# A change to a kernel

A Trainium2 kernel in raw Bass. Each change is traced through the code before it is run; then its result is given, and at the end why.

## The inputs

From the reference program:

~~~python
D_MODEL = 1024
BATCH = 1
SEQ = 512
DEPTH = 1
CHUNK = 64
D_MIX = D_MODEL
GM_GROUPS = 8
GM_GROUP_DIM = 64
GM_WIDTH = GM_GROUPS * GM_GROUP_DIM
GM_BLOCK = 128
DN_HEADS = 4
DN_HEAD_DIM = 128
DN_WIDTH = DN_HEADS * DN_HEAD_DIM
DN_CONV = 4
D_IN = 2 * GM_WIDTH + 4 * DN_WIDTH + 2 * DN_HEADS
D_FF = 2816
EPS = 1e-6
N_META = 16
BLOCK = 128
PAD = BLOCK - N_META
HEAD_DIM = 64
SB_HEADS = 8
SB_WIDTH = SB_HEADS * HEAD_DIM
SWA_Q_HEADS = 16
SWA_KV_HEADS = 2
SWA_GROUP = SWA_Q_HEADS // SWA_KV_HEADS
SWA_WIDTH = SWA_Q_HEADS * HEAD_DIM
SWA_KV_WIDTH = SWA_KV_HEADS * HEAD_DIM
WINDOW = 128
ROPE_THETA = 10000.0
RMS_EPS = 1e-6
SPLITS = (SB_WIDTH, SB_WIDTH, SB_WIDTH, SWA_WIDTH, SWA_KV_WIDTH, SWA_KV_WIDTH, SB_WIDTH, SWA_WIDTH, D_MODEL, D_MODEL)
IN_COLS = sum(SPLITS)
_drawn_inputs = setup_inputs
def setup_inputs(seed=0):
    out = dict(first_inputs(seed))
    for name, value in second_inputs(seed + 1).items():
        if name != "x":
            out[name + "_2"] = value
    return out
def setup_inputs(seed=0):
    import zlib
    import numpy as np
    out = dict(_drawn_inputs(seed))
    spreads = {}
    factors = {'gm_ln_g': 3.445,
     'gm_ln_b': 8.0,
     'dn_norm': 3.304,
     'ffn2_norm': 3.352,
     'norm_gain_2': 8.0,
     'attn_sinks_2': 8.0,
     'final_norm_gain_2': 2.702}
    for name, (base, spread) in spreads.items():
        noise = np.random.default_rng([zlib.crc32(name.encode()), seed]).standard_normal(out[name].shape)
        drawn = base * np.exp(spread * noise) if base else spread * noise
        out[name] = __import__('jax').numpy.asarray(drawn.astype(out[name].dtype))
    for name, factor in factors.items():
        out[name] = (out[name] * factor).astype(out[name].dtype)
    return out
~~~

## The kernel

This version passes the check below. Parts that the changes do not touch are left out, as marked.

~~~python
from contextlib import ExitStack
import numpy as np
import concourse.bass as bass
from concourse import mybir
P = 128
F32 = mybir.dt.float32
F32R = mybir.dt.float32r
ALU = mybir.AluOpType
ACT = mybir.ActivationFunctionType
AX_X = mybir.AxisListType.X
T = 512
D = 1024
KD = D // P
TT = T // P
FF = 2816
FP = FF // (2 * P)
SLAB = 2048
SC = SLAB // KD
META = 16
TM = META + T
CH = 64
NC = T // CH
H = 4
LEVELS = 6
GG = 8
HD = 64
# ... lines 27 to 31 left out
N_MIX = N_FFN1 + 3 * FP
# ... lines 33 to 39 left out
N_SLABS = N_OUT2 + 4
def constants():
    i, j = np.arange(P)[:, None], np.arange(P)[None, :]
    same = i // CH == j // CH
# ... lines 44 to 52 left out
    half = HD // 2
# ... lines 54 to 70 left out
def program(nc, a, out):
    with ExitStack() as ctx:
        sem = lambda name: ctx.enter_context(nc.semaphore(name))
        cursor = [(nc.sbuf_base + 31) // 32 * 32]
        def sb(name, shape, dt=F32):
            t = nc.alloc_sbuf_tensor_at(name, shape, dt, offset=cursor[0])
            cursor[0] += (4 * int(np.prod(shape[1:])) + 31) // 32 * 32
            return t
# ... lines 79 to 93 left out
        rtok = sb("rtok", [P, TT])
        sq = sb("sq", [P, 2, T])
        smalls_at = cursor[0]
        sumsq = sb("sumsq", [P, TM])
        gs = sb("gs", [P, 2, T])
        hf = sb("hf", [P, 2, T])
# ... lines 100 to 113 left out
        cumT, same, half0, half1 = (mixm[:, n] for n in range(4))
# ... lines 115 to 120 left out
        ya = sb("ya", [P, 4, T])
# ... lines 122 to 128 left out
        vb = sb("vb", [P, H, T])
# ... lines 130 to 141 left out
        S = sb("S", [P, 2, T])
        vtok_at = cursor[0]
        vtok = sb("vtok", [P, TT, T])
# ... lines 145 to 163 left out
        yh = lambda k: ya_hi[:, k] if k < 4 else yb_hi[:, k - 4]
# ... lines 165 to 167 left out
        s_e, s_beta, s_a, s_t, s_g, s_ea = (sm[:, n] for n in range(6))
# ... lines 169 to 175 left out
        Qs = sb("Qs", [P, 4, T])
        Ks = sb("Ks", [P, 4, TM])
        Vs = sb("Vs", [P, TT, T])
# ... lines 179 to 183 left out
        Vw = sb("Vw", [P, TT, P])
        Vwm = sb("Vwm", [META, P])
        attm = sb("attm", [P, 1408])
        scan_mask, neg_diag, win_mask, meta_mask = attm[:, 0:512], attm[:, 512:640], attm[:, 640:896], attm[:, 896:1408]
# ... lines 188 to 192 left out
        cosT, sinT = ropec[:, 5 * P:5 * P + TM], ropec[:, 5 * P + TM:]
        kraw = sb("kraw", [P, TM])
        cursor[0] = work_at
# ... lines 196 to 201 stand in the diff
        cursor[0] = region
        g_lowt = sb("g_lowt", [P, 12, T])
# ... lines 204 to 209 left out
        assert cursor[0] <= nc.sbuf_usable_end
# ... lines 211 to 213 left out
        ost = sb("ost", [P, TT, D])
        gain_row = sb("gain_row", [P, D])
        gt = lambda t: g_lowt[:, t] if t < 12 else g_hight[:, t - 12]
        banks = [ctx.enter_context(nc.psum_tensor(f"bank{i}", [P, 512], F32)) for i in range(8)]
# ... lines 218 to 223 left out
        x_loaded = [sem(f"x_loaded{t}") for t in range(TT)]
        consts, hvec_in, rows_in, row0_in = sem("consts"), sem("hvec_in"), sem("rows_in"), sem("row0_in")
        slab_loaded = [sem("slab_loaded0"), sem("slab_loaded1")]
        hi_done, split_done = sem("hi_done"), sem("split_done")
        eighths = sem("eighths")
        xT_mm, x_ready, cols_ready = sem("xT_mm"), sem("x_ready"), sem("cols_ready")
        sq_done, acc_done, stat_mm, ln_done, rstd_done = (
            sem(s) for s in ("sq_done", "acc_done", "stat_mm", "ln_done", "rstd_done"))
        xhi_done, xlo_done, gain_done = sem("xhi_done"), sem("xlo_done"), sem("gain_done")
        rt_mm, rt_done, r4_st, r4_ln, f_done = sem("rt_mm"), sem("rt_done"), sem("r4_st"), sem("r4_ln"), sem("f_done")
        meta_act, meta_dve, meta_mm, meta_loaded = sem("meta_act"), sem("meta_dve"), sem("meta_mm"), sem("meta_loaded")
        out_done = sem("out_done")
        f_gate, f_up, f_silu, f_mul, f_hi, f_lo = (sem(s) for s in ("f_gate", "f_up", "f_silu", "f_mul", "f_hi", "f_lo"))
        mix_in, lnc_in = sem("mix_in"), sem("lnc_in")
        rw_done, conv_step, conv_done, qkv_done = sem("rw_done"), sem("conv_step"), sem("conv_done"), sem("qkv_done")
        ba_split, ba_mm, act_sm, dve_sm, cum_mm = sem("ba_split"), sem("ba_mm"), sem("act_sm"), sem("dve_sm"), sem("cum_mm")
        ws_mm, ws_done = sem("ws_mm"), sem("ws_done")
        l2sq, l2mm, l2rn, l2n, va_done = sem("l2sq"), sem("l2mm"), sem("l2rn"), sem("l2n"), sem("va_done")
        r_mm, kq_mm, kt_mm, vt_mm = sem("r_mm"), sem("kq_mm"), sem("kt_mm"), sem("vt_mm")
        rs_done, er_done, exp_done = sem("rs_done"), sem("er_done"), sem("exp_done")
        arg_done, at_done, qd_done, l_done, tok_done, vb_done = (
            sem(s) for s in ("arg_done", "at_done", "qd_done", "l_done", "tok_done", "vb_done"))
        ln_st, ln_act, ln_app = sem("ln_st"), sem("ln_act"), sem("ln_app")
        m_done, t_init, z_mm0, pp_mm, pp_copy, zt_mm, z_sub, t_sub = (
            sem(s) for s in ("m_done", "t_init", "z_mm0", "pp_mm", "pp_copy", "zt_mm", "z_sub", "t_sub"))
        nw_mm, nw_done, sgu_mm, ya_done = sem("nw_mm"), sem("nw_done"), sem("sgu_mm"), sem("ya_done")
        fz_ev = sem("fz_ev")
        vn_mm, vn_done, su_mm, s_done, o_mm, f_ev, ya_mul = (
            sem(s) for s in ("vn_mm", "vn_done", "su_mm", "s_done", "o_mm", "f_ev", "ya_mul"))
        ob_done, ob_sq, ob_mm, ob_rn, ob_nrm, yb_done, y_hi, y_lo = (
            sem(s) for s in ("ob_done", "ob_sq", "ob_mm", "ob_rn", "ob_nrm", "yb_done", "y_hi", "y_lo"))
        att_in, kr_mm, kr_st, kr_done, rot_mm, rp_st, rope_done = (
            sem(s) for s in ("att_in", "kr_mm", "kr_st", "kr_done", "rot_mm", "rp_st", "rope_done"))
        zm_mm, am_st, gm_st, z_mm, a_st, d_st, g_done, w_done, x_mm, e_done, pv_mm = (
            sem(s) for s in ("zm_mm", "am_st", "gm_st", "z_mm", "a_st", "d_st", "g_done", "w_done", "x_mm", "e_done", "pv_mm"))
        tm_done, wm_done, xm_mm, em_done, pvm_mm, o1_done, f2_ev = (
            sem(s) for s in ("tm_done", "wm_done", "xm_mm", "em_done", "pvm_mm", "o1_done", "f2_ev"))
        zsilu, bz_done = sem("zsilu"), sem("bz_done")
        z2_mm, s_st, s2_done, p2_done, n_st, pn_done, x2_mm, e2_done, pv2_mm, o2_done = (
# ... lines 263 to 269 stand in the diff
            return banks[(4 if s < 2 else 0) + t][:, SC * (s % 2):SC * (s % 2) + SC]
        def gain(q, d):
# ... lines 272 to 277 left out
        vwf = gs[:].rearrange("p a b -> p (a b)")[:, 0:TM]
        w3 = lambda u: (gs[:, 0], gs[:, 1], hf[:, 0])[u % 3]
        block = ctx.enter_context(nc.Block())
        @block.sync
        def _(sp):
# ... lines 283 to 287 left out
            def ffn(n0, wg, wu, wd):
# ... lines 289 to 291 left out
                if n0:
                    load(n0, g[:, :, 0:SC])
                load(n0 + 1, u[:, :, 0:SC])
                with sp.Fori(1, FP) as i:
                    load(n0 + 2 * i, g[:, :, bass.ds(i * SC, SC)], n0 % 2)
                    load(n0 + 2 * i + 1, u[:, :, bass.ds(i * SC, SC)], (n0 + 1) % 2)
# ... lines 298 to 343 left out
            for t in range(TT):
                sp.wait_ge(ost_v, 2 * t + 2)
                sp.dma_start(ov[t], ost[:, t]).then_inc(out_done, 16)
            sp.wait_ge(out_done, 16 * TT)
        @block.gpsimd
        def _(pool):
            parts = pool.alloc_register("high_parts")
            def split(n, slot, loads):
                pool.wait_ge(slab_loaded[slot], 16 * loads)
                if not isinstance(n, int) or n >= 2:
                    pool.wait_ge(eighths, 8 * (n - 1))
                done = n + 1
                if not isinstance(n, int):
                    pool.reg_add(parts, parts, 1)
                    done = parts
                nc.gpsimd.tensor_scalar(w_hi[:, slot], raw[:, slot], 1.0, 0.0, ALU.mult, ALU.add).then_inc(hi_done, 1)
                pool.wait_ge(hi_done, done)
                nc.gpsimd.tensor_tensor(w_lo[:, slot], raw[:, slot], w_hi[:, slot].bitcast(F32), ALU.subtract).then_inc(split_done, 1)
            pool.wait_ge(split_done, 1)
            split(1, 1, 1)
            def slabs(n0, n1):
                pool.reg_mov(parts, n0)
# ... lines 366 to 375 stand in the diff
                if h >= 2:
                    pool.wait_ge(at_done, h - 1)
# ... lines 378 to 383 stand in the diff
            for t in range(TT):
                nc.gpsimd.tensor_scalar(vtok[:, t], vtok[:, t], mv[:, t, 0:1], rln[:, t:t + 1], ALU.subtract, ALU.mult).then_inc(ln_app, 1)
            for step, op in ((0, ALU.mult), (1, ALU.add)):
# ... lines 387 to 394 stand in the diff
            A = nc.scalar.activation
            def high(q, d):
                act.wait_ge(x_ready, 8 * q + d + 1)
                nc.scalar.mul(xn_hi[:, d, META:TM], xT[:, d], gain(q, d)).then_inc(xhi_done, 1)
            def square(q, d):
                if 8 * q + d >= 2:
                    act.wait_ge(acc_done, 8 * q + d - 1)
                A(sq[:, d % 2], xT[:, d], ACT.Square).then_inc(sq_done, 1)
            def root(q):
                act.preload_act_table_set("natural_log_exp_and_others")
                act.wait_ge(stat_mm, q + 1)
                A(rstd[:], banks[4][:], ACT.Ln, bias=epsc, scale=1.0 / D).then_inc(ln_done, 1)
                act.wait_ge(ln_done, q + 1)
                A(rstd[:], rstd[:], ACT.Exp, scale=-0.5).then_inc(rstd_done, 1)
# ... lines 409 to 413 left out
            def ffn(base):
                def pair(i, guard):
                    for f in range(2):
                        act.wait_ge(f_gate, base + 2 * i + f + 1)
                        A(gs[:, f], gs[:, f], ACT.Silu).then_inc(f_silu, 1)
                    for f in range(2):
                        act.wait_ge(f_mul, base + 2 * i + f + 1)
                        dst = h_hi[:, bass.ds(2 * i + f, 1), :] if guard else h_hi[:, f:f + 1, :]
                        nc.scalar.copy(dst.rearrange("p a t -> p (a t)"), hf[:, f]).then_inc(f_hi, 1)
                pair(0, False)
                if base == 0:
                    act.wait_ge(meta_dve, 2)
                    nc.scalar.copy(xn_hi[:, :, 0:META], meta_f[:]).then_inc(meta_act, 1)
# ... lines 427 to 457 left out
            for j in range(12):
                if j == 8:
# ... lines 460 to 463 left out
                    A(hp(s_e), ba[:, 0:4], ACT.Exp, scale=-1.0).then_inc(act_sm, 1)
                    act.wait_ge(dve_sm, 2)
                    A(s_t, s_a, ACT.Abs).then_inc(act_sm, 1)
                    act.wait_ge(act_sm, 2)
                    A(s_t, s_t, ACT.Exp, scale=-1.0).then_inc(act_sm, 1)
                    act.wait_ge(act_sm, 3)
                    A(s_t, s_t, ACT.Ln, bias=1.0).then_inc(act_sm, 1)
                    A(s_ea[:, 0:4], hvec[:, 1], ACT.Exp).then_inc(act_sm, 1)
                    act.wait_ge(dve_sm, 7)
                    A(s_eg, s_c[:, 0], ACT.Exp).then_inc(act_sm, 1)
                    act.wait_ge(dve_sm, 9)
                    A(s_kd, s_kd, ACT.Exp).then_inc(act_sm, 1)
                    A(egl[:], s_c[:, 2:4], ACT.Exp).then_inc(act_sm, 1)
                    def l2_root(i):
# ... lines 478 to 480 left out
                        A(gs[:, i % 2], banks[4 + i % 2][:], ACT.Ln, bias=epsc).then_inc(l2rn, 1)
                        act.wait_ge(l2rn, 2 * i + 1)
                        A(gs[:, i % 2], gs[:, i % 2], ACT.Exp, scale=-0.5).then_inc(l2rn, 1)
                    for i in range(9):
                        if i < 8:
                            act.wait_ge(qkv_done, i + 1)
                            if i >= 2:
                                act.wait_ge(l2mm, i - 1)
                            A(sq[:, i % 2], qkv[:, i], ACT.Square).then_inc(l2sq, 1)
                        if i:
                            l2_root(i - 1)
# ... lines 492 to 503 stand in the diff
                    act.wait_ge(arg_done, 2 * h)
                    act.wait_ge(er_done, h)
                else:
                    act.wait_ge(l2n, 8)
                nc.scalar.copy(gs[:, 0], banks[2][:]).then_inc(rs_done, 1)
# ... lines 509 to 511 left out
                A(gs[:, 1], gs[:, 0], ACT.Exp).then_inc(er_done, 1)
                for part, bias in ((0, s_ngc), (1, s_c[:, 0])):
                    act.wait_ge(arg_done, 2 * h + part + 1)
                    for p in range(4):
# ... lines 516 to 521 stand in the diff
                    A(rln[:], mv[:, :, 1], ACT.Ln, bias=epsc).then_inc(ln_act, 1)
                    act.wait_ge(ln_act, 1)
                    A(rln[:], rln[:], ACT.Exp, scale=-0.5).then_inc(ln_act, 1)
                for level in range(1, LEVELS):
                    for hh in range(2):
# ... lines 527 to 529 left out
                            act.wait_ge(zt_mm, n - 1)
                        nc.scalar.copy(Pp[:, hh], banks[hh][:]).then_inc(pp_copy, 1)
            for h in range(H):
# ... lines 533 to 545 stand in the diff
                    act.wait_ge(ob_done, h + 1)
                    if h >= 2:
                        act.wait_ge(ob_mm, h - 1)
                    A(sq[:, h % 2], vb[:, h], ACT.Square).then_inc(ob_sq, 1)
                if h:
# ... lines 551 to 554 left out
                    A(gs[:, e % 2], banks[4 + e % 2][:], ACT.Ln, bias=epsc, scale=1.0 / P).then_inc(ob_rn, 1)
                    act.wait_ge(ob_rn, 2 * e + 1)
                    A(gs[:, e % 2], gs[:, e % 2], ACT.Exp, scale=-0.5).then_inc(ob_rn, 1)
            for h in range(H):
                act.wait_ge(yb_done, h + 1)
                nc.scalar.copy(yh(4 + h), vb[:, h]).then_inc(y_hi, 1)
            norm(2)
            ffn(2 * FP)
            for d in range(KD):
                high(3, d)
                act.wait_ge(acc_done, 24 + 2 * d)
                A(sq[:, 0], xT[:, d], ACT.Square).then_inc(sq_done, 1)
                A(sq[:, 1], xT[:, d], ACT.Square, scale=cols[:, V_FIN1 + d:V_FIN1 + d + 1]).then_inc(sq_done, 1)
            root(3)
            act.wait_ge(r4_st, 2)
            A(gs[:, 1], gs[:, 1], ACT.Ln, bias=epsc, scale=1.0 / D).then_inc(r4_ln, 1)
            act.wait_ge(r4_ln, 1)
            A(gs[:, 1], gs[:, 1], ACT.Exp, scale=-0.5).then_inc(r4_ln, 1)
            act.wait_ge(rt_done, 2)
            for s in range(2):
                for t in range(TT):
                    if t % 2 == 0:
                        act.wait_ge(eighths, 8 * (N_P2 + 4 + s) + 2 * t + 4)
                    nc.scalar.mul(Vs[:, t, s * SC:(s + 1) * SC], banks[4 + t // 2][:, SC * (t % 2):SC * (t % 2) + SC], rtok[:, t:t + 1]).then_inc(pt_ev, 1)
                nc.scalar.copy(Vm[:, s * SC:(s + 1) * SC], banks[6][0:META, 0:SC]).then_inc(pt_ev, 1)
            act.wait_ge(vw_mm, 2)
# ... lines 581 to 594 stand in the diff
                    n = (u % 4 + 1) * P
                    act.wait_ge(z_mm, u + 1)
                    if u >= 2:
                        act.wait_ge(g_done, u - 1)
                    A(sq[:, u % 2, 0:n], banks[u % 2][:, 0:n], ACT.Abs).then_inc(a_st, 1)
                    act.wait_ge(a_st, 3 * u + 1)
                    A(sq[:, u % 2, 0:n], sq[:, u % 2, 0:n], ACT.Exp, scale=-1.0).then_inc(a_st, 1)
                    act.wait_ge(a_st, 3 * u + 2)
                    A(sq[:, u % 2, 0:n], sq[:, u % 2, 0:n], ACT.Ln, bias=1.0).then_inc(a_st, 1)
                u = step - 1
                if 0 <= u < 32:
                    n = (u % 4 + 1) * P
                    act.wait_ge(g_done, u + 1)
                    A(w3(u)[:, 0:n], w3(u)[:, 0:n], ACT.Exp).then_inc(w_done, 1)
                    if u % 4 == 3:
                        h = u // 4
                        act.wait_ge(tm_done, h + 1)
                        A(wm[:, h % 2], wm[:, h % 2], ACT.Exp).then_inc(wm_done, 1)
                u = step - 2
                if 0 <= u < 32:
# ... lines 615 to 618 left out
                    nc.scalar.copy(wT[:, u % 2, 0:n], banks[2 + u % 2][:, 0:n]).then_inc(e_done, 1)
                    if u % 4 == 3:
# ... lines 621 to 624 left out
                        nc.scalar.copy(wTm[:], banks[5][0:META, :]).then_inc(em_done, 1)
# ... lines 626 to 688 left out
        def _(dve):
# ... lines 690 to 717 left out
            def ffn(base, n0, q):
                def pair(i, guard):
# ... lines 720 to 858 left out
            for g in range(2):
                for hh in range(2):
# ... lines 861 to 866 left out
                    V.tensor_tensor(quarters(Tm[:, hh]), over4(ident), quarters(Mm[:, hh]), ALU.subtract).then_inc(t_init, 1)
                for hh in range(2):
                    h = 2 * g + hh
                    dve.wait_ge(z_mm0, h + 1)
                    V.tensor_tensor(quarters(Z[:, h]), over4(ident), quarters(banks[2 + hh][:]), ALU.subtract).then_inc(z_sub, 1)
                for level in range(LEVELS):
# ... lines 873 to 880 left out
                    for hh in range(2 if level else 0):
# ... lines 882 to 885 left out
                            dve.wait_ge(z_sub, g * 2 * LEVELS + hh + 1)
                        V.tensor_tensor(Z[:, h], Z[:, h], banks[2 + hh][:], ALU.subtract).then_inc(z_sub, 1)
# ... lines 888 to 894 stand in the diff
                        dve.wait_ge(ln_st, 4)
                        for t in range(TT):
                            V.bn_aggr(mv[:, t], st6[:, t]).then_inc(ln_st, 1)
            for m in range(4):
                dve.wait_ge(sgu_mm, m + 1)
                V.tensor_tensor(quarters(ya[:, m]), quarters(banks[m][:]), over4(bs[:, m]), ALU.add).then_inc(ya_done, 1)
            def ya_low(m):
                dve.wait_ge(y_hi, m + 1)
                V.tensor_tensor(yl(m), ya[:, m], yh(m).bitcast(F32), ALU.subtract).then_inc(y_lo, 1)
            for c in range(NC):
                r = slice(CH * (c % 2), CH * (c % 2) + CH)
                dve.wait_ge(vn_mm, c + 1)
                V.tensor_copy(vnew[r], banks[4][r]).then_inc(vn_done, 1)
                if c < NC - 1:
# ... lines 909 to 911 left out
                    else:
                        dve.wait_ge(s_done, c)
                        for h in range(H):
                            hc = slice(h * P, (h + 1) * P)
                            ins = V.scalar_tensor_tensor(out=S[:, (c + 1) % 2, hc], in0=S[:, c % 2, hc],
                                                         scalar=egl[:, c % 2, 4 * h + c // 2:4 * h + c // 2 + 1], in1=banks[5][:, hc],
                                                         op0=ALU.mult, op1=ALU.add)
                        ins.then_inc(s_done, 1)
                if 1 <= c <= 4:
                    dve.wait_ge(f_ev, c)
                    dve.wait_ge(ya_done, c)
# ... lines 923 to 936 stand in the diff
                                       op0=ALU.mult, op1=ALU.mult).then_inc(ob_nrm, 1)
                dve.wait_ge(ob_nrm, h + 1)
                dve.wait_ge(f_ev, 4 + h + 1)
                V.tensor_tensor(vb[:, h], vb[:, h], zT[:, h], ALU.mult).then_inc(yb_done, 1)
            for h in range(H):
                dve.wait_ge(y_hi, 4 + h + 1)
                dve.wait_ge(yb_done, h + 1)
                V.tensor_tensor(yl(4 + h), vb[:, h], yh(4 + h).bitcast(F32), ALU.subtract).then_inc(y_lo, 1)
            for m in range(KD + 1):
                if m < KD:
                    dve.wait_ge(eighths, 8 * N_OUT1 + 4 * m + 4)
                    V.tensor_tensor(xT[:, m], xT[:, m], banks[m % 4][:], ALU.add).then_inc(x_ready, 1)
# ... lines 949 to 952 left out
            V.tensor_tensor(gs[:, 1], banks[5][:], rstd[:], ALU.mult).then_inc(r4_st, 1)
            dve.wait_ge(r4_st, 1)
            V.tensor_tensor(gs[:, 1], gs[:, 1], rstd[:], ALU.mult).then_inc(r4_st, 1)
            V.memset(factor[:, 0:META], 1.0).then_inc(f_done, 1)
            dve.wait_ge(r4_ln, 2)
            V.tensor_tensor(factor_t, rstd[:], gs[:, 1], ALU.mult).then_inc(f_done, 1)
            dve.wait_ge(f_done, 2)
            for j in range(4):
                dve.wait_ge(eighths, 8 * N_P2 + 4 * j + 4)
                V.scalar_tensor_tensor(out=Qs[:, j], in0=banks[j][:], scalar=0.125, in1=factor_t, op0=ALU.mult, op1=ALU.mult).then_inc(pq_ev, 1)
                if j == 0:
                    token_factor(2)
            for j in range(6):
                dst = Ks[:, j] if j < 4 else kraw[:] if j == 4 else vwf
                dve.wait_ge(eighths, 8 * (N_P2 + 2) + 4 * j + 4 if j < 4 else 8 * (N_P2 + 6) + 4 * (j - 4) + 4)
# ... lines 968 to 976 left out
            def rope_k(g):
# ... lines 978 to 981 left out
                for half in range(2):
                    hc = slice(264 * half, 264 * half + 264)
                    V.tensor_tensor(hf[:, half, 0:264], banks[(5, 7)[half]][:, 0:264], sinT[:, hc], ALU.mult).then_inc(kr_st, 1)
                    V.tensor_tensor(Kw[:, g, hc], banks[2 + half][:, 0:264], cosT[:, hc], ALU.mult).then_inc(kr_st, 1)
                for half in range(2):
                    hc = slice(264 * half, 264 * half + 264)
                    dve.wait_ge(kr_st, 4 * g + 2 * half + 2)
                    V.tensor_tensor(Kw[:, g, hc], Kw[:, g, hc], hf[:, half, 0:264], ALU.add).then_inc(kr_done, 1)
            def q_ev(j):
                dve.wait_ge(eighths, 8 * (N_P2 + 7) + 4 * j + 4)
# ... lines 992 to 994 left out
                else:
                    dve.wait_ge(vw_mm, 2)
                V.scalar_tensor_tensor(out=gs[:, j % 2], in0=banks[j % 2][:], scalar=0.125, in1=factor_t, op0=ALU.mult, op1=ALU.mult).then_inc(pq_ev, 1)
            rope_k(0)
            q_ev(0)
            for j in range(8):
# ... lines 1001 to 1003 left out
                dve.wait_ge(pq_ev, 16 + j + 1)
# ... lines 1005 to 1008 left out
                V.tensor_tensor(hf[:, j % 2], banks[(6, 4)[j % 2]][:], sinT[:, META:], ALU.mult).then_inc(rp_st, 1)
                V.tensor_tensor(Qw[:, j], gs[:, j % 2], cosT[:, META:], ALU.mult).then_inc(rp_st, 1)
                dve.wait_ge(rp_st, 2 * j + 2)
                V.tensor_tensor(Qw[:, j], Qw[:, j], hf[:, j % 2], ALU.add).then_inc(rope_done, 1)
                if j == 0:
                    rope_k(1)
# ... lines 1015 to 1032 stand in the diff
                    bank = banks[u % 2]
                    dve.wait_ge(a_st, 3 * u + 3)
                    if u >= 1:
                        dve.wait_ge(d_st, 4 * u)
                    V.scalar_tensor_tensor(out=hf[:, 1, 0:n], in0=bank[:, 0:n], scalar=0.0, in1=sq[:, u % 2, 0:n], op0=ALU.max, op1=ALU.add).then_inc(d_st, 1)
# ... lines 1038 to 1041 left out
                    V.tensor_tensor_scan(w[:, ::-1], hf[:, 1, 0:n][:, ::-1], scan_mask[:, T - n:T][:, ::-1], 0.0, ALU.add, ALU.mult).then_inc(d_st, 1)
# ... lines 1043 to 1045 left out
                    V.tensor_tensor(w, bank[:, 0:n], w, ALU.subtract).then_inc(d_st, 1)
                    dve.wait_ge(d_st, 4 * u + 4)
                    V.tensor_tensor(w[:, n - P:n], w[:, n - P:n], neg_diag, ALU.add).then_inc(g_done, 1)
                    if u % 4 == 3:
# ... lines 1050 to 1056 stand in the diff
                if u >= 10 and u % 8 == 2:
                    j = (u - 10) // 8
                    dve.wait_ge(pvm_mm, 2 * j + 2)
                    V.tensor_copy(Qs[:, j], banks[4][:]).then_inc(o1_done, 1)
            V.tensor_scalar(tiny[:, 32:48], sinks[:], -1.0, None, ALU.mult).then_inc(s_st, 1)
            for j in range(4):
                dve.wait_ge(zsilu, j + 1)
                dve.wait_ge(o1_done, j + 1)
                V.tensor_tensor(zs[:, j], zs[:, j], Qs[:, j], ALU.mult).then_inc(bz_done, 1)
            for step in range(32 + 4):
                v = step
                if v < 32:
# ... lines 1069 to 1076 left out
                    elif v == 0:
                        dve.wait_ge(x_mm, 32)
                    V.tensor_tensor(s2, b2, win_mask[:, o:].unsqueeze(1).to_broadcast([P, 2, 256 - o]), ALU.add).then_inc(s_st, 1)
# ... lines 1080 to 1087 left out
                    V.tensor_tensor(tiny[:, c + 4:c + 6], tiny[:, c + 2:c + 4], tiny[:, 32 + 2 * j:34 + 2 * j], ALU.subtract).then_inc(s2_done, 1)
# ... lines 1089 to 1147 left out
        def _(pe):
# ... lines 1149 to 1184 left out
            def ffn(base, n0, q):
                def pair(i, first):
# ... lines 1187 to 1240 left out
            pe.wait_ge(x_loaded[TT - 1], 16)
            for d in range(KD - 1):
                turn(TT - 1, d, True)
            pe.wait_ge(cols_ready, 1)
            for t in range(TT):
                turn(t, KD - 1, t == TT - 1)
# ... lines 1247 to 1254 left out
            def lengths(i0):
                for i in range(i0, min(i0 + 2, 8)):
                    pe.wait_ge(l2sq, i + 1)
                    if i < 2:
                        pe.wait_ge(dve_sm, 7)
                    else:
                        pe.wait_ge(l2rn, 2 * i - 3)
                    mm1(banks[4 + i % 2][:], ones, sq[:, i % 2], start=True, stop=True).then_inc(l2mm, 1)
            for j in range(12):
                n, f = N_MIX + j // 2, j % 2
# ... lines 1265 to 1268 left out
                if j >= 4:
                    pe.wait_ge(rw_done, j - 3)
# ... lines 1271 to 1276 stand in the diff
                if j >= 9:
                    lengths(4 * j - 36)
# ... lines 1279 to 1287 left out
                if j == 3:
                    pe.wait_ge(ba_split, 4)
                    for k in range(KD):
                        c = slice(8 * k, 8 * k + P)
                        ins = three(banks[4][:], wba_hi[:, c], wba_lo[:, c], xn_hi[:, k, META:TM], xn_lo[:, k, META:TM], k == 0, k == KD - 1)
                    ins.then_inc(ba_mm, 1)
                if j == 6:
                    pe.wait_ge(dve_sm, 1)
# ... lines 1296 to 1306 stand in the diff
                    w = slice(k * SC, (k + 1) * SC)
                    o = bank[:, c0:c0 + SC]
                    mm1(o, xn_hi[:, k, c], w_hi[:, n % 2, w], start=k == 0, stop=False)
                    mm1(o, xn_hi[:, k, c], w_lo[:, n % 2, w], start=False, stop=False)
# ... lines 1311 to 1336 stand in the diff
                    ins = nc.tensor.transpose(banks[6][:, c], vT(h)[:, c], ident)
                ins.then_inc(vt_mm, 1)
                if h:
                    pe.wait_ge(l_done, h)
                for c in pair:
                    ins = mm1(banks[3][:, c], kT(h)[:, c], kT(h)[:, c], start=True, stop=True)
# ... lines 1343 to 1348 stand in the diff
                    pe.wait_ge(m_done, g * LEVELS * 2 + hh + 1)
                    if g:
                        pe.wait_ge(z_sub, 2 * LEVELS - 1 + hh)
                    for c in pair:
                        ins = nc.tensor.transpose(banks[2 + hh][:, c], Mm[:, hh, c], ident)
                    ins.then_inc(z_mm0, 1)
                for level in range(1, LEVELS):
                    last = level == LEVELS - 1
                    for hh in range(2):
# ... lines 1358 to 1363 left out
                        for c in pair:
                            ins = mm1(banks[hh][:, c], Mm[:, hh, c], Z[:, h, c], start=True, stop=True)
                        ins.then_inc(pp_mm, 1)
                    for hh in range(2):
# ... lines 1368 to 1372 left out
                        elif g:
# ... lines 1374 to 1377 left out
                        for c in pair:
# ... lines 1379 to 1515 left out
            def rotate_q(j):
                pe.wait_ge(pq_ev, 16 + j + 1)
# ... lines 1518 to 1521 left out
                mm1(banks[(6, 4)[j % 2]][:], rot_q, gs[:, j % 2], start=True, stop=True).then_inc(rot_mm, 1)
            pe.wait_ge(pq_ev, 16)
# ... lines 1524 to 1526 left out
            for j in range(8):
                if j >= 2:
                    pe.wait_ge(pq_ev, 16 + j - 1)
# ... lines 1530 to 1537 left out
            def gate_steps(count):
                for i in range(gate_at[0], gate_at[0] + count):
# ... lines 1540 to 1542 left out
                            pe.wait_ge(f2_ev, t - 1)
                        else:
                            pe.wait_ge(rope_done, 8)
# ... lines 1546 to 1558 stand in the diff
                    h, t = u // 4, u % 4
                    r, j, n = slice(HD * (h % 2), HD * (h % 2) + HD), h // 2, (t + 1) * P
                    if u >= 2:
                        pe.wait_ge(g_done, u - 1)
                    else:
                        pe.wait_ge(pq_ev, 24)
                    mm1(banks[u % 2][:, 0:n], Qs[r, j, t * P:(t + 1) * P], Ks[r, j, META:META + n], start=True, stop=True).then_inc(z_mm, 1)
                    gate_steps(1)
                u = step - 2
                if 0 <= u < 32:
# ... lines 1569 to 1575 left out
                    if t == 3:
# ... lines 1577 to 1579 left out
                        for b in range(TT):
                            ins = nc.tensor.transpose(banks[5][0:META, b * P:(b + 1) * P], wm[:, h % 2, b * META:(b + 1) * META], ident)
# ... lines 1582 to 1585 left out
                if 0 <= u < 32:
                    h, t = u // 4, u % 4
                    r, hc = slice(HD * (h % 2), HD * (h % 2) + HD), slice(HD * h, HD * h + HD)
# ... lines 1589 to 1718 left out
~~~

## The check

Each version is built for the chip and then run in the instruction-level simulator with its race detector on. The run must end, and the outputs must be finite and agree with the reference within bounds. A version can fail by a data race, a semaphore race, a deadlock, NaN or inf, wrong values, a read of memory that it has not written, or a refusal by the build. The simulator fills memory that was never written with NaN and refuses most reads of bytes that still belong to an earlier tile.

## Change 1, to the kernel above

~~~diff
--- before.py
+++ after.py
@@ -196,6 +196,7 @@
         wT = sb("wT", [P, 2, T])
         argm = sb("argm", [P, T])
         ctok = sb("ctok", [P, 32])
+        kblk = sb("kblk", [P, 4, 2 * META])
         wm = sb("wm", [P, 2, HD])
         wTm = sb("wTm", [META, T])
         assert cursor[0] <= nc.sbuf_usable_end
@@ -263,7 +264,7 @@
             sem(s) for s in ("z2_mm", "s_st", "s2_done", "p2_done", "n_st", "pn_done", "x2_mm", "e2_done", "pv2_mm", "o2_done"))
         a_hi, a_lo, sb_ev, sw_st, mg_done, mghi_done, mglo_done = (
             sem(s) for s in ("a_hi", "a_lo", "sb_ev", "sw_st", "mg_done", "mghi_done", "mglo_done"))
-        vw_mm = sem("vw_mm")
+        vw_mm, vg_done, kb_done = sem("vw_mm"), sem("vg_done"), sem("kb_done")
         pq_ev, pt_ev, th_done = sem("pq_ev"), sem("pt_ev"), sem("th_done")
         fsq_done, fsum_done, fln_done, ost_v = sem("fsq_done"), sem("fsum_done"), sem("fln_done"), sem("ost_v")
         def out_bank(s, t):
@@ -366,10 +367,10 @@
                 with pool.Fori(n0 // 2, n1 // 2) as i:
                     split(2 * i, 0, i + 1)
                     split(2 * i + 1, 1, i + 1)
-            last_before = N_MIX + 9
-            assert N_SLABS % 2 and last_before % 2 == 0
-            slabs(2, last_before)
-            split(last_before, 0, last_before // 2 + 1)
+            n = N_MIX + 7
+            assert N_SLABS % 2 and n % 2 == 0
+            slabs(2, n)
+            split(n, 0, n // 2 + 1)
             for h in range(H):
                 e = (sq, hf)[h % 2]
                 pool.wait_ge(rs_done, h + 1)
@@ -378,6 +379,9 @@
                     pool.wait_ge(l_done, h - 1)
                 nc.gpsimd.tensor_tensor(quarters(e[:, 0]), quarters(gs[:, 0]), over4(neg_incl), ALU.add).then_inc(arg_done, 1)
                 nc.gpsimd.tensor_tensor(quarters(e[:, 1]), over4(neg_strict), quarters(gs[:, 0]), ALU.subtract).then_inc(arg_done, 1)
+                if h == 1:
+                    split(n + 1, 1, n // 2 + 1)
+            split(n + 2, 0, n // 2 + 2)
             pool.wait_ge(ln_act, 2)
             pool.wait_ge(ln_st, 8)
             pool.wait_ge(lnc_in, 32)
@@ -387,8 +391,8 @@
                 for t in range(TT):
                     pool.wait_ge(ln_app, 4 * step + t + 1)
                     nc.gpsimd.tensor_tensor(vtok[:, t], vtok[:, t], lnc[:, step], op).then_inc(ln_app, 1)
-            split(last_before + 1, 1, last_before // 2 + 1)
-            slabs(last_before + 2, N_SLABS - 1)
+            split(n + 3, 1, n // 2 + 2)
+            slabs(n + 4, N_SLABS - 1)
             split(N_SLABS - 1, 0, N_SLABS // 2 + 1)
         @block.scalar
         def _(act):
@@ -492,12 +496,12 @@
                     act.preload_act_table(ACT.Silu)
                 act.wait_ge(conv_done, j + 1)
                 A(qkv[:, j], hf[:, j % 2], ACT.Silu).then_inc(qkv_done, 1)
-            for b in range(4):
-                act.wait_ge(eighths, 8 * (N_MIX + 6) + 4 * b + 4)
-                for t in range(2 * (b % 2), 2 * (b % 2) + 2):
-                    A(vtok[:, t, (b // 2) * SC:(b // 2 + 1) * SC], banks[(6, 7, 0, 1)[b]][:, (t % 2) * SC:(t % 2 + 1) * SC],
-                      ACT.Gelu_apprx_tanh, scale=rtok[:, t:t + 1]).then_inc(va_done, 1)
             act.preload_act_table_set("natural_log_exp_and_others")
+            def gate_ev(j):
+                t = j % 4
+                act.wait_ge(eighths, 8 * (N_MIX + 6) + 2 * j + 2)
+                nc.scalar.mul(vtok[:, t, (j // 4) * SC:(j // 4 + 1) * SC], banks[(7, 0, 1, 7)[j // 2]][:, (j % 2) * SC:(j % 2 + 1) * SC],
+                              rtok[:, t:t + 1]).then_inc(va_done, 1)
             for h in range(H):
                 act.wait_ge(r_mm, h + 1)
                 if h:
@@ -516,6 +520,11 @@
                         e = (sq, hf)[h % 2][:, part, p * P:(p + 1) * P]
                         A(e, e, ACT.Exp,
                           bias=bias[:, 4 * h + p:4 * h + p + 1]).then_inc(exp_done, 1)
+                for j in ((0, 1), (2, 3), (4,), (5, 6, 7))[h]:
+                    gate_ev(j)
+            act.wait_ge(va_done, 8)
+            for t in range(TT):
+                A(vtok[:, t], vtok[:, t], ACT.Gelu_apprx_tanh).then_inc(vg_done, 1)
             for g in range(2):
                 if g:
                     act.wait_ge(ln_st, 8)
@@ -533,13 +542,14 @@
                 act.wait_ge(nw_mm, h + 1)
                 nc.scalar.mul(kb[:, h], banks[6 + h % 2][:], -1.0).then_inc(nw_done, 1)
             for c in range(NC):
+                if c >= 4:
+                    act.wait_ge(ya_mul, 4)
+                    nc.scalar.copy(yh(c - 4), ya[:, c - 4]).then_inc(y_hi, 1)
                 act.wait_ge(fz_ev, c + 1)
                 if c < 4:
                     A(gs[:, c % 2], gs[:, c % 2], ACT.Gelu_apprx_tanh).then_inc(f_ev, 1)
                 else:
                     A(zT[:, c - 4], zT[:, c - 4], ACT.Silu).then_inc(f_ev, 1)
-                    act.wait_ge(ya_mul, 4)
-                    nc.scalar.copy(yh(c - 4), ya[:, c - 4]).then_inc(y_hi, 1)
             act.preload_act_table_set("natural_log_exp_and_others")
             for h in range(H + 1):
                 if h < H:
@@ -581,14 +591,13 @@
             nc.scalar.copy(Vw[:].rearrange("p a b -> p (a b)"), banks[4][:]).then_inc(pt_ev, 1)
             nc.scalar.copy(Vwm[:], banks[6][0:META, 0:P]).then_inc(pt_ev, 1)
             act.preload_act_table_set("natural_log_exp_and_others")
-            for half in range(2):
-                act.wait_ge(zm_mm, half + 1)
-                A(sq[:, 0, 256 * half:256 * half + 256], banks[2 + half][:, 0:256], ACT.Abs).then_inc(am_st, 1)
+            act.wait_ge(zm_mm, 1)
+            A(sq[:, 0], banks[2][:], ACT.Abs).then_inc(am_st, 1)
+            act.wait_ge(am_st, 1)
+            A(sq[:, 0], sq[:, 0], ACT.Exp, scale=-1.0).then_inc(am_st, 1)
             act.wait_ge(am_st, 2)
-            A(sq[:, 0], sq[:, 0], ACT.Exp, scale=-1.0).then_inc(am_st, 1)
-            act.wait_ge(am_st, 3)
             A(sq[:, 0], sq[:, 0], ACT.Ln, bias=1.0).then_inc(am_st, 1)
-            act.wait_ge(gm_st, 2)
+            act.wait_ge(gm_st, 1)
             for step in range(32 + 3):
                 u = step
                 if u < 32:
@@ -888,7 +897,7 @@
                         if level < LEVELS - 1:
                             V.tensor_tensor(Tm[:, hh], Tm[:, hh], banks[4 + hh][:], ALU.subtract).then_inc(t_sub, 1)
                     if g == 0 and level in (2, 3):
-                        dve.wait_ge(va_done, 8)
+                        dve.wait_ge(vg_done, TT)
                         for t in range(2 * level - 4, 2 * level - 2):
                             V.bn_stats(st6[:, t], vtok[:, t]).then_inc(ln_st, 1)
                     if g == 0 and level == 4:
@@ -923,14 +932,15 @@
                     V.tensor_tensor(ya[:, c - 1], ya[:, c - 1], gs[:, (c - 1) % 2], ALU.mult).then_inc(ya_mul, 1)
                 if c > 4:
                     ya_low(c - 5)
+                if c == NC - 1:
+                    ya_low(3)
+                    dve.wait_ge(o_mm, NC)
+                    for h in range(H):
+                        V.tensor_copy(vb[:, h], banks[h][:]).then_inc(ob_done, 1)
                 dve.wait_ge(eighths, 8 * (N_MIX + 8) + 4 * c + 4)
                 if 2 <= c < 4:
                     dve.wait_ge(ya_mul, c - 1)
                 V.tensor_tensor(gs[:, c % 2] if c < 4 else zT[:, c - 4], banks[6 + c % 2][:], rstd[:], ALU.mult).then_inc(fz_ev, 1)
-            dve.wait_ge(o_mm, NC)
-            for h in range(H):
-                V.tensor_copy(vb[:, h], banks[h][:]).then_inc(ob_done, 1)
-            ya_low(3)
             for h in range(H):
                 dve.wait_ge(ob_rn, 2 * h + 2)
                 V.scalar_tensor_tensor(out=vb[:, h], in0=vb[:, h], scalar=cols[:, V_DN:V_DN + 1], in1=gs[:, h % 2],
@@ -1015,18 +1025,20 @@
             def gate_ev(t):
                 dve.wait_ge(eighths, 8 * (N_P2 + 11) + 4 * t + 4)
                 V.tensor_tensor(zs[:, t] if t < 12 else gt(t - 12), banks[6 + t % 2][:], factor_t, ALU.mult).then_inc(f2_ev, 1)
-            dve.wait_ge(am_st, 4)
+            V.memset(kblk[:], 0.0).then_inc(kb_done, 1)
+            dve.wait_ge(kb_done, 1)
+            dve.wait_ge(pq_ev, 12)
+            for half in range(2):
+                r = slice(HD * half, HD * half + HD)
+                V.tensor_copy(kblk[r, :, META * half:META * half + META], Ks[r, :, 0:META]).then_inc(kb_done, 1)
+            dve.wait_ge(am_st, 3)
             dve.wait_ge(rope_done, 8)
-            for half in range(2):
-                c = slice(256 * half, 256 * half + 256)
-                V.scalar_tensor_tensor(out=hf[:, 0, c], in0=banks[2 + half][:, 0:256], scalar=0.0, in1=sq[:, 0, c], op0=ALU.max, op1=ALU.add).then_inc(gm_st, 1)
+            V.scalar_tensor_tensor(out=hf[:, 0], in0=banks[2][:], scalar=0.0, in1=sq[:, 0], op0=ALU.max, op1=ALU.add).then_inc(gm_st, 1)
+            dve.wait_ge(gm_st, 1)
+            V.tensor_tensor_scan(gs[:, 0, ::-1], meta_mask[:, ::-1], hf[:, 0, ::-1], 0.0, ALU.mult, ALU.add).then_inc(gm_st, 1)
             dve.wait_ge(gm_st, 2)
-            V.tensor_tensor_scan(gs[:, 0, ::-1], meta_mask[:, ::-1], hf[:, 0, ::-1], 0.0, ALU.mult, ALU.add).then_inc(gm_st, 1)
+            V.tensor_tensor(argm[:], banks[2][:], gs[:, 0], ALU.subtract).then_inc(gm_st, 1)
             dve.wait_ge(gm_st, 3)
-            for half in range(2):
-                c = slice(256 * half, 256 * half + 256)
-                V.tensor_tensor(argm[:, c], banks[2 + half][:, 0:256], gs[:, 0, c], ALU.subtract).then_inc(gm_st, 1)
-            dve.wait_ge(gm_st, 5)
             for u in range(32 + 4):
                 if u < 32:
                     n = (u % 4 + 1) * P
@@ -1050,7 +1062,7 @@
                         h = u // 4
                         if h >= 2:
                             dve.wait_ge(xm_mm, h - 1)
-                        V.tensor_tensor(wm[:, h % 2].rearrange("p (a b) -> p a b", a=4), argm[:, 256 * (h % 2) + 64 * (h // 2):256 * (h % 2) + 64 * (h // 2) + 64].rearrange("p (a b) -> p a b", a=4),
+                        V.tensor_tensor(wm[:, h % 2].rearrange("p (a b) -> p a b", a=4), argm[:].rearrange("p (j t h m) -> p j h t m", j=4, t=4, h=2)[:, h // 2, h % 2],
                                         ctok[:, 4 * h:4 * h + 4].unsqueeze(2).to_broadcast([P, 4, META]), ALU.subtract).then_inc(tm_done, 1)
                 if u < 32 and (3 * u + 3) // 8 > 3 * u // 8:
                     gate_ev(3 * u // 8)
@@ -1271,6 +1283,11 @@
                 else:
                     pe.wait_ge(x_ready, 8 + 5 + j)
                 feature_steps(n, f, 0, 4, banks[j % 4])
+                if j == 9:
+                    pe.wait_ge(dve_sm, 6)
+                    for i, w in enumerate((cumT, same, half0, half1)):
+                        ins = mm1(banks[5][:, 16 * i:16 * i + 16], w, s_g, start=True, stop=True)
+                    ins.then_inc(cum_mm, 1)
                 if j >= 10:
                     lengths(4 * j - 38)
                 feature_steps(n, f, 4, KD, banks[j % 4])
@@ -1296,11 +1313,6 @@
                     for t in range(TT):
                         ins = nc.tensor.transpose(banks[5][:, 8 * t:8 * t + 8], baf[:, t * P:(t + 1) * P], ident[0:8, 0:8])
                     ins.then_inc(ba_mm, 1)
-                if j == 8:
-                    pe.wait_ge(dve_sm, 6)
-                    for n, w in enumerate((cumT, same, half0, half1)):
-                        ins = mm1(banks[5][:, 16 * n:16 * n + 16], w, s_g, start=True, stop=True)
-                    ins.then_inc(cum_mm, 1)
             def token_tile(n, t, bank, c0):
                 c = slice(META + t * P, META + (t + 1) * P)
                 for k in range(KD):
@@ -1311,26 +1323,32 @@
                     ins = mm1(o, xn_lo[:, k, c], w_hi[:, n % 2, w], start=False, stop=k == KD - 1)
                     if k % 4 == 3:
                         ins.then_inc(eighths, 1)
-            for j in range(8):
+            def gate_tile(j):
                 n, t = N_MIX + 6 + j // 4, j % 4
                 if t == 0:
                     pe.wait_ge(split_done, n + 1)
-                    pe.wait_ge(ws_done, 2) if j == 0 else pe.wait_ge(rw_done, 12)
-                token_tile(n, t, banks[(6, 7, 0, 1)[j // 2]], SC * (j % 2))
+                if j == 0:
+                    pe.wait_ge(ws_done, 2)
+                elif j == 6:
+                    pe.wait_ge(va_done, 2)
+                token_tile(n, t, banks[(7, 0, 1, 7)[j // 2]], SC * (j % 2))
+            pair = [slice(p * P, (p + 1) * P) for p in range(4)]
+            gate_tile(0)
+            gate_tile(1)
             pe.wait_ge(l2n, 8)
-            pe.wait_ge(va_done, 4)
+            pe.wait_ge(rw_done, 12)
             for h in range(H):
                 if h:
                     pe.wait_ge(rs_done, h)
                 for p in range(4):
                     ins = mm1(banks[2][:, p * P:(p + 1) * P], s_g[:, 4 * h + p:4 * h + p + 1].to_broadcast([P, P]), cumT, start=True, stop=True)
                 ins.then_inc(r_mm, 1)
-                pair = [slice(p * P, (p + 1) * P) for p in range(4)]
                 if h:
                     pe.wait_ge(tok_done, 2 * h)
                 for c in pair:
                     ins = nc.tensor.transpose(banks[5][:, c], kT(h)[:, c], ident)
                 ins.then_inc(kt_mm, 1)
+                pe.wait_ge(qkv_done, 8 + h + 1)
                 if h:
                     pe.wait_ge(vb_done, h)
                 for c in pair:
@@ -1343,6 +1361,9 @@
                 for c in pair:
                     ins = mm1(banks[4][:, c], kT(h)[:, c], qT(h)[:, c], start=True, stop=True)
                 ins.then_inc(kq_mm, 1)
+                for j in ((2, 3), (4,), (5,), (6, 7))[h]:
+                    gate_tile(j)
+            pe.wait_ge(va_done, 8)
             for g in range(2):
                 for hh in range(2):
                     h = 2 * g + hh
@@ -1546,13 +1567,11 @@
                     feature_steps(N_P2 + 11 + t // 2, t % 2, k, k + 1, banks[6 + t % 2])
                 gate_at[0] += count
             pe.wait_ge(kr_done, 4)
+            pe.wait_ge(kb_done, 3)
             for i in range(4 * TT):
-                j, t, c = i // TT, i % TT, i * META
-                for half in range(2):
-                    r = slice(HD * half, HD * half + HD)
-                    ins = mm1(banks[2 + half][:, c:c + META], Qs[r, j, t * P:(t + 1) * P], Ks[r, j, 0:META], start=True, stop=True)
-                    if i == 4 * TT - 1:
-                        ins.then_inc(zm_mm, 1)
+                j, t, c = i // TT, i % TT, i * 2 * META
+                ins = mm1(banks[2][:, c:c + 2 * META], Qs[:, j, t * P:(t + 1) * P], kblk[:, j], start=True, stop=True)
+            ins.then_inc(zm_mm, 1)
             for step in range(32 + 3):
                 u = step
                 if u < 32:
~~~

### Trace

1. The hunks, in order.
- H1: new SBUF tensor `kblk` [P,4,32], 512 bytes per partition; `wm` and `wTm` move up by 512.
- H2: new semaphores `vg_done`, `kb_done`.
- H3–H5 (Pool): `n = N_MIX + 7`; slab splits n+1 and n+2 move into and after the head loop.
- H6–H7 (ScalarE): the Gelu evacuation becomes `gate_ev` (a mul, `va_done`) inside the head loop, banks (7,0,1,7); the Gelu follows in place (`vg_done`).
- H8 (ScalarE): the `yh` copy moves ahead of the `fz_ev` wait.
- H9 (ScalarE): the meta Abs reads bank 2 alone; `am_st` and `gm_st` are renumbered.
- H10 (VectorE): `bn_stats` waits `vg_done`.
- H11 (VectorE): `ya_low(3)` and the `vb` copies move into c = 7.
- H12–H13 (VectorE): `kblk` is built; new `argm` layout.
- H14–H15 (TensorE): `cum_mm` moves from the end of j = 8 to the middle of j = 9.
- H16–H17 (TensorE): `gate_tile` is interleaved with the heads.
- H18 (TensorE): the meta matmul writes all of bank 2.

2. Parity assert. `N_MIX = N_FFN1 + 3 * FP` with FP = 11, and `N_FFN1` is left out. The old assert needs N_MIX + 9 even, so N_MIX is odd and N_MIX + 7 is even. Write M for N_MIX. Slot and load counts: slab n+1 is in slot 1 with (n+1)//2+1 = n//2+1 loads; n+2 in slot 0 with n//2+2; n+3 in slot 1 with n//2+2. `slabs(n + 4, ...)` starts at M+11, as `last_before + 2` did. The counts agree.

3. Do the splits deadlock? `split(k)` waits `eighths >= 8(k-1)`. Each `token_tile` adds 2. After the twelve feature tiles eighths = 8(M+6), and gate tile j brings it to 8(M+6)+2j+2.
- split(M+7) needs 8(M+6), given before any gate tile. Pool then enters the heads.
- split(M+8), after h = 1, needs 8(M+7), which means tiles 0–3. TensorE issues 0 and 1 before the heads and 2 and 3 after h = 0. Those need only `split_done` M+7 and `ws_done`.
- Tile 4, after TensorE h = 1, needs `split_done >= M+8`, which split(M+7) gives.
- split(M+9), after Pool's loop, needs tile 7. Tile 6 waits `va_done >= 2`, given by ScalarE after its h = 0.
- ScalarE h = 1 needs tile 3, h = 2 tile 4, h = 3 tile 7. TensorE h = 3 waits `rs_done` 3, `tok_done` 6, `vb_done` 3 and `l_done` 3, all from head 2. ScalarE's head-2 exponentials come before `gate_ev(4)`.

No cycle forms among the printed lines. The SP load order is left out.

4. Gate tile banks. Tiles 0,1 go to bank 7; 2,3 to bank 0; 4,5 to bank 1; 6,7 to bank 7. Each tile takes 256 columns, so two tiles share a bank on all 128 partitions. Bank 0 was last used by feature tile j = 8 and bank 1 by j = 9. `pe.wait_ge(rw_done, 12)` precedes tile 2 and covers both. The head loop uses banks 2, 5, 6, 3, 4, none of them a gate bank. Bank 7's reuse at tile 6 is closed by `pe.wait_ge(va_done, 2)`.

5. Does ScalarE read a half-bank while TensorE writes the other half? The old wait was `4 * b + 4`, both tiles of the bank. The new wait is `2 * j + 2`, one tile. The Trainium skill, "PSUM — Partial Sum Buffer", states that a TensorE write and a ScalarE read in one bank and quadrant collide even at disjoint columns, so the guard must be by bank.
- `gate_ev(0)` comes after ScalarE's `r_mm >= 1`. That matmul follows tiles 0 and 1, and the Trainium skill, "TensorE: Matmul & The Clock Gate", states that matmuls complete in program order. Bank 7 is complete.
- `gate_ev(2)` and `gate_ev(3)` follow `r_mm >= 2`, issued after tiles 2 and 3. Closed by that wait.
- `gate_ev(4)` runs in ScalarE h = 2, after `r_mm >= 3`, so tile 4 is complete. It reads bank 1 columns 0:256. Tile 5 writes bank 1 columns 256:512 at the end of TensorE h = 2. TensorE's waits up to there are `rs_done` 2, `tok_done` 4, `qkv_done` 11, `vb_done` 2, `l_done` 2, and lines 1343–1348 in part; all are head-1 events. `gate_tile(5)` has t = 1 and j is neither 0 nor 6, so it waits on nothing. ScalarE waits only `eighths >= 8(M+6)+10`, while tile 5 ends at +12. Nothing orders the read against tile 5's 24 matmuls.
- `gate_ev(5)` waits +12 and follows `r_mm >= 4`: closed.
- `gate_ev(6)` waits +14 and reads bank 7 columns 0:256. TensorE issues tile 7 directly after tile 6 with no wait, writing bank 7 columns 256:512. ScalarE is released the moment tile 6 completes, or is otherwise unordered with tile 7. This is a second bank conflict, and one likely to overlap in time.

Finding: two unordered ScalarE-read and TensorE-write pairs on one bank, banks 1 and 7.

6. After the heads. `pe.wait_ge(va_done, 8)` frees banks 0 and 1 for the level loop. `act.wait_ge(va_done, 8)` precedes the in-place Gelu, and `bn_stats` waits `vg_done >= 4`. Whether `vtok` shares bytes with head-loop buffers depends on lines 145–163, which are left out.

7. H8 and H11. At c = 4 ScalarE waits `ya_mul >= 4`, which VectorE gives at its c = 4 after `f_ev >= 4` from ScalarE c = 3: no cycle. `ya_low(3)` at c = 7 needs `y_hi >= 4`, from ScalarE c = 7, which follows `fz_ev >= 7` from VectorE c = 6: met. `o_mm >= 8` now precedes `fz_ev` 8; TensorE's lines for it are left out.

8. H14. `cum_mm` writes bank 5 after `dve_sm >= 6`, and `lengths(0)` still follows it at the end of j = 9, so `dve_sm` 7 stays reachable. The loop variable is now `i`, so `n` survives for the second `feature_steps`. The feature group is in bank 1, so its bits are untouched.

9. H12, H13, H18. `kblk` is zeroed and `dve.wait_ge(kb_done, 1)` precedes the copies, whose partitions match on both sides. TensorE waits `kb_done >= 3` (1 + 2). Output column = 32(4j+t) + 16·half + m, 512 in all, matching `"p (j t h m)"` with j=4, t=4, h=2, m=16. `am_st` ends at 3 and `gm_st` runs 1, 2, 3, both matching their waits. ScalarE's Abs on bank 2 precedes VectorE's read through `am_st >= 3`. The earlier owner of the `work_at` bytes under `kblk` is left out; the memset has no printed wait directly before it.

10. Weighing. Counts, layouts and wait cycles close on the printed lines. The first fault met is `gate_ev(4)` reading bank 1 with no order against tile 5; `gate_ev(6)` against tile 7 in bank 7 follows. Both orderings are missing on every schedule. The run is forecast to fail with a PSUM bank conflict, a data race.

Verdict before the run: it fails with a data race (chance of passing: 22 in 100).

### Result

The version failed with a data race.

~~~text
PsumBankConflict: PSUM bank conflict (core 0): Activation READ(bank1) and the earlier PE WRITE(bank1) both use PSUM bank 1, partitions 0-31, and nothing orders them: the earlier instruction is PE instruction #2172 and engine Activation is only synchronized with PE instructions through #2132.
Prior Instruction I-5559 :  PE Matmult out=[dt.float32@bank1_set+256:[[512, 128], [1, 256]]] in=[dt.float32r@w_hi_50_set+1792:[[4096, 128], [1, 256]], dt.float32r@xn_lo_54_set+3840:[[4224, 128], [1, 128]]] start_tensor_calc=False stop_tensor_calc=True tile_size=(128, 128) tile_position=(0, 0)  update:S[eighths]++1
Current Instruction I-809 : ACT Activation wait:S[eighths]>=322 out=[dt.float32@vtok_90_set+256:[[2048, 128], [1, 256]]] in=[dt.float32@bank1_set:[[512, 128], [1, 256]], 0, dt.float32@rtok_62_set:[[4, 128], [1, 1]], 0] func=ActivationFunctionType.Identity  update:S[va_done]++1
~~~

## Trying a fix

Step 5 found this. I-809 is `gate_ev(4)`, whose wait for 322 is 8 * 39 + 10 with `N_MIX` 33; I-5559 is tile 5, `bank1_set+256`. A repair can make each read wait for both tiles of its bank, which also covers `gate_ev(6)` against tile 7.

~~~diff
--- before.py
+++ after.py
@@ -500,5 +500,5 @@
             def gate_ev(j):
                 t = j % 4
-                act.wait_ge(eighths, 8 * (N_MIX + 6) + 2 * j + 2)
+                act.wait_ge(eighths, 8 * (N_MIX + 6) + 4 * (j // 2) + 4)
                 nc.scalar.mul(vtok[:, t, (j // 4) * SC:(j // 4 + 1) * SC], banks[(7, 0, 1, 7)[j // 2]][:, (j % 2) * SC:(j % 2 + 1) * SC],
                               rtok[:, t:t + 1]).then_inc(va_done, 1)
~~~

The waits become +4, +8, +12 and +16 per pair, so no tile of a bank is still being written when ScalarE reads it. Tile 5 ends TensorE's h = 2 and tile 7 its h = 3; on the printed lines both need only events of the previous head, and tile 6 needs `va_done` 2, so no cycle forms. The remaining risk lies later: the bytes under `kblk`, left-out waits on renumbered semaphores, and the moved `vb` copies. Chance of passing: 79 in 100.

The patched version passed the check.

The run confirms that the patched waits order every gate read in the simulator and that no later fault was hidden; it was not run on a chip. The patch cures the fault. It gives up the overlap of `gate_ev(4)` with tile 5 and of `gate_ev(6)` with tile 7, and keeps the interleaving. The forecast's "both need only events of the previous head" is false: tile 5 also follows `qkv_done` 11 and tile 7 `qkv_done` 12, both given before the heads.

## Why change 1 failed

The rule comes from the Trainium skill, "PSUM — Partial Sum Buffer": two engines in one bank and quadrant collide even at disjoint columns, so the order must cover the bank. The kernel before the change was protected by `4 * b + 4`, which waited for both tiles of a bank. On a chip an overlap in time raises `PSUM_COLLISION` and can return wrong data.

The trace in hindsight. Step 5 decided it. One slip there: "all are head-1 events" includes `qkv_done` 11, which comes from the Silu of feature j = 10, before the heads. Step 3's "need only `split_done` M+7 and `ws_done`" is false for tiles 2 and 3, which also follow `l2n` 8, `rw_done` 12 and `qkv_done` 9. The second fault, `gate_ev(6)` against tile 7 in bank 7, was not reported by the run; the patched version removes it by waiting for 328 instead of 326. Steps 2, 3, 4, 6, 7 and 9 rested partly on left-out lines; the patched version's pass settles those doubts in the simulator.

To carry over. When a PSUM evacuation is split finer or interleaved with the matmuls that feed it, list which tiles share a bank. Check that every TensorE write to the bank and quadrants of a read is ordered before that read or after it, by the read's own wait or by another, and not just the writes to the columns read.
